# Second-level Strassen for product 4 of the second matmul, with the weight-sum preparation, the interleaved job schedule and the matmul1 tail rearranged

A Trainium2 kernel in Tile, reviewed for correctness before it was run.

## The reference

~~~python
import numpy as np
def setup_inputs():
    batch, seq_len, hidden_dim = 8, 1024, 1024
    intermediate_dim = 4 * hidden_dim
    return {
        "x": np.random.randn(batch, seq_len, hidden_dim).astype(np.float32),
        "w1": np.random.randn(hidden_dim, intermediate_dim).astype(np.float32),
        "w2": np.random.randn(intermediate_dim, hidden_dim).astype(np.float32),
    }
def reference(x: np.ndarray, w1: np.ndarray, w2: np.ndarray) -> np.ndarray:
    h = x @ w1
    h = 0.5 * h * (1 + np.tanh(np.sqrt(2 / np.pi) * (h + 0.044715 * h ** 3)))
    return (h @ w2).astype(np.float32)
import numpy as _np_drawn
_drawn = setup_inputs
def setup_inputs():
    _np_drawn.random.seed(129880786)
    return _drawn()
~~~

## The kernel before

This version passed the check below.

~~~python
from contextlib import ExitStack
import concourse.bass as bass
import concourse.tile as tile
from concourse import bass_utils, mybir
from concourse.masks import make_identity
from concourse._compat import with_exitstack
F32 = mybir.dt.float32
DT = mybir.dt.float16
GT = mybir.dt.float16
GELU = mybir.ActivationFunctionType.Gelu_apprx_tanh
ADD = mybir.AluOpType.add
SUB = mybir.AluOpType.subtract
P = 128
B_TERMS = {
    1: ("11", SUB, "22"),
    2: ("11", None, None),
    3: ("12", ADD, "22"),
    4: ("21", ADD, "11"),
    5: ("22", None, None),
    6: ("11", ADD, "12"),
    7: ("21", ADD, "22"),
}
A_TERMS = {
    1: ("11", "22"),
    2: ("21", "22"),
    3: ("11", None),
    4: ("22", None),
    5: ("12", "11"),
    6: ("21", "11"),
    7: ("12", "22"),
}
SUMS = (4, 1, 3, 7, 6)
PLAIN = (2, 5)
BLOCKS = ("21", "11", "22", "12")
MADE_INNER = (6, 7)
FROM_2 = (2,)
IN_M1 = ({}, {2: (5, 0), 8: (5, 1)}, {0: (1, 0), 2: (1, 1), 4: (3, 0), 6: (3, 1)})
INNER = MADE_INNER + FROM_2 + (1, 3, 5)
IN_PLACE = (6, 7)
ORDER = (4, 5, 1, 2, 3, 7, 6)
FILL = (
    {(3, 2): 1, (3, 3): 2, (6, 0): 2, (6, 1): 1, (6, 2): 2, (6, 3): 2},
    {(7, 2): 1, (7, 3): 1, (3, 0): 1, (3, 1): 1, (3, 2): 1, (3, 3): 2, (6, 0): 1, (6, 1): 1, (6, 2): 2, (6, 3): 2},
)
W_TERMS = {1: "11", 2: "21", 3: "22"}
W_SUMS = {1: (5, "12", SUB, "11"), 2: (6, "22", SUB, 1), 3: (7, "22", SUB, "12"), 4: (4, "21", SUB, 2)}
S_TERMS = {1: "11", 2: "12", 4: "22"}
S_SUMS = {1: (5, "21", ADD, "22"), 2: (6, 1, SUB, "11"), 3: (7, "11", SUB, "21"), 4: (3, "12", SUB, 2)}
EARLY = ((1, "11"), (1, "21"), (2, "11"), (2, "21"), (6, "11"), (6, "21"))
W_ORDER = (1, 2, 6, 5, 7, 3, 4)
def slots(table):
    return {(int(k[0]), int(k[1])): v.split() for k, v in (row.split(":") for row in table.split(";"))}
FILL_2 = slots("""00:x122 x112 a11 a12 a13 a14 x222 x212 x622 x612 x621 x611
    ;11:x522;13:a21;14:a22;15:a23;16:a24;17:x521
    ;21:u0 u1;23:a31 u2;24:a32;25:a33;26:a34;27:u3 x511
    ;31:x512;32:d11;33:a51;34:a52;35:a53;36:a54;37:d22 d21 d12
    ;51:e11 e22;53:a61 e21;54:a62;55:a63;56:a64;57:e12 x721
    ;61:x722 x711;62:x712 m11;63:a71;64:a72;65:a73 m22;66:a74;67:m21 m12
    ;71:f11 f12;72:f21 f22;73:n5;74:n1;75:n2;76:n7;77:n6""".replace("\n    ", ""))
@with_exitstack
def kernel_body(
    ctx: ExitStack,
    tc: tile.TileContext,
    x: bass.AP,
    w1: bass.AP,
    w2: bass.AP,
    out: bass.AP,
):
    nc = tc.nc
    x2 = x.flatten_outer_dims()
    out2 = out.flatten_outer_dims()
    T, H = x2.shape
    _, I = w1.shape
    _, O = w2.shape
    SB = 1024
    HT = SB // 2
    NSB = T // SB
    KH = H // P // 2
    NI = I // P // 2
    OH = O // 2
    NQ = HT // P
    QC = 4
    QW = QC * P
    HALF = QC * OH // 2
    up = ctx.enter_context(tc.tile_pool(name="up", bufs=26))
    gp = ctx.enter_context(tc.tile_pool(name="gp", bufs=1))
    gcp = ctx.enter_context(tc.tile_pool(name="gcp", bufs=4))
    tp = ctx.enter_context(tc.tile_pool(name="tp", bufs=10))
    consts = ctx.enter_context(tc.tile_pool(name="consts", bufs=1))
    dram = ctx.enter_context(tc.tile_pool(name="dram", bufs=1, space=bass.MemoryType.DRAM))
    xdram = ctx.enter_context(tc.tile_pool(name="xdram", bufs=2, space=bass.MemoryType.DRAM))
    pp = ctx.enter_context(tc.tile_pool(name="pp", bufs=8, space=bass.MemoryType.PSUM))
    w1v = w1.rearrange("(k p) (b i) -> b p k i", p=P, b=2)
    w2v = w2.rearrange("(a c p) (b o) -> b a p c o", a=2, p=P, b=2)
    w1_d = [dram.tile([P, 7, KH * QW], DT, name=f"w1_d{q}") for q in range(NI // QC)]
    raw_d = [dram.tile([P, 4, KH * QW], DT, name=f"raw_d{q}") for q in range(NI // QC)]
    in_d = {m: dram.tile([P, 4, NI // 2, OH // 2], DT, name=f"in_d{m}") for m in INNER}
    w2_d = [dram.tile([P, 7, QC * OH], DT, name=f"w2_d{q}") for q in range(NI // QC)]
    raw2_d = [dram.tile([P, 4, QC * OH], DT, name=f"raw2_d{q}") for q in range(NI // QC)]
    def psum():
        return pp.tile([P, HT], F32, name="ps")
    def temp():
        return tp.tile([P, HT], F32, name="tmp")
    def unit(rows, cols):
        return up.tile([P, rows, cols], DT, name="u")
    def tt(out, in0, in1, op, pin=False):
        i = nc.vector.tensor_tensor(out=out, in0=in0, in1=in1, op=op)
        if pin:
            tc.keep_in_program_order(i)
    def chunks(t):
        return t.rearrange("p o (c n) -> p o c n", c=QC)
    def flat(t):
        return t.rearrange("p a b -> p (a b)")
    def load_in_order(out, in_, **kw):
        return tc.keep_in_program_order(nc.sync.dma_start(out=out, in_=in_, **kw))
    def act_copy(out, in_):
        tc.keep_in_program_order(nc.scalar.copy(out=out, in_=in_))
    def pool_copy(out, in_):
        pool_last[0] = nc.gpsimd.tensor_copy(out=out, in_=in_)
    pool_last = [None]
    def columns(t, c, n=1):
        h, c = divmod(c, 2)
        return t[:, h * KH:(h + 1) * KH, c * P:(c + n) * P]
    gelu_last = [None]
    def cast_in(dst, src, cast, staged=False, view=lambda st: st):
        if staged:
            st = up.tile([P] + list(src.shape[1:]), F32, name="u")
        else:
            st = gcp.tile([P] + list(src.shape[1:]), F32, name="gc")
        load_in_order(st, src)
        cast(out=dst, in_=view(st))
    class MadeQuad:
        def __init__(self, q, first, store):
            self.q, self.first, self.store, self.ops = q, first, store, {}
            self.raw = {f"{a}{b}": unit(2 * KH, 2 * P) for b in (1, 2) for a in (2, 1)}
            for m in PLAIN:
                self.ops[m] = self.raw[B_TERMS[m][0]]
            if not first:
                for b, t in self.raw.items():
                    nc.sync.dma_start(out=flat(t), in_=raw_d[q][:, BLOCKS.index(b), :])
        def load(self):
            for b, t in self.raw.items():
                k0 = (int(b[0]) - 1) * KH
                halves = t.rearrange("p (h k) n -> p k h n", h=2)
                for k in range(0, KH, 2):
                    cast_in(
                        halves[:, k:k + 2],
                        w1v[int(b[1]) - 1, :, k0 + k:k0 + k + 2, self.q * QW:(self.q + 1) * QW],
                        nc.scalar.copy if k else pool_copy,
                        view=lambda st: st.rearrange("p k (h n) -> p k h n", h=2),
                    )
        def load_cols(self, c, n):
            cs = slice(c * P, (c + n) * P)
            kn = 2 * KH // n
            for b in range(2):
                cast = pool_copy if b and c else nc.scalar.copy
                for k in range(2 * KH - kn, -1, -kn):
                    st = gcp.tile([P, kn, n * P], F32, name="gc")
                    load_in_order(st, w1v[b, :, k:k + kn, cs])
                    for a in range(k // KH, (k + kn) // KH):
                        cast(
                            out=columns(self.raw[f"{a + 1}{b + 1}"], c, n),
                            in_=st[:, a * KH - k:(a + 1) * KH - k, :],
                        )
            return c, n
        def sum(self, m, cols=None, pin=False):
            u, op, v = B_TERMS[m]
            if m not in self.ops:
                self.ops[m] = unit(2 * KH, 2 * P)
            out, in0, in1 = (
                t if cols is None else columns(t, *cols)
                for t in (self.ops[m], self.raw[u], self.raw[v])
            )
            tt(out, in0, in1, op, pin or not self.first)
            if self.store:
                self.stored = nc.gpsimd.dma_start(out=w1_d[self.q][:, m - 1, :], in_=flat(self.ops[m]))
        def chunk(self, m, c):
            return columns(self.ops[m], c % QC)
        def keep_raw(self):
            for b, t in self.raw.items():
                load_in_order(raw_d[self.q][:, BLOCKS.index(b), :], flat(t))
    def stored(d, raw, m):
        return raw[:, BLOCKS.index(B_TERMS[m][0]), :] if m in PLAIN else d[:, m - 1, :]
    class StoredHalf:
        def __init__(self, i):
            q, h = divmod(i, 2)
            self.ops = {}
            n = KH * 2 * P
            for k, m in enumerate(ORDER):
                if k % 2 == 0:
                    two = up.tile([P, 2, KH, 2 * P], DT, name="u")
                self.ops[m] = two[:, k % 2]
                nc.sync.dma_start(
                    out=self.ops[m].rearrange("p k n -> p (k n)"),
                    in_=stored(w1_d[q], raw_d[q], m)[:, h * n:(h + 1) * n],
                )
        def chunk(self, m, c):
            return self.ops[m][:, :, c % 2 * P:(c % 2 + 1) * P]
    def load_pieces(m):
        pieces = []
        for q in range(NI // QC):
            pieces.append(unit(2, HALF))
            nc.sync.dma_start(out=flat(pieces[q]), in_=stored(w2_d[q], raw2_d[q], m))
        return pieces
    class XOps(dict):
        def __init__(self, blocks):
            self.blocks = blocks
            self[3], self[4] = blocks["11"], blocks["22"]
        def make(self, *ms, cols=slice(None), pin=False, over=False):
            for m in ms:
                u, v = A_TERMS[m]
                if m not in self:
                    self[m] = self.blocks[u] if over and m in IN_PLACE else unit(KH, HT)
                tt(self[m][:, :, cols], self.blocks[u][:, :, cols], self.blocks[v][:, :, cols], SUB, pin)
    def x_blocks():
        return {b: unit(KH, HT) for b in ("22", "21", "12", "11")}
    def keep_clock(bank, n):
        for _ in range(n):
            tc.keep_in_program_order(
                nc.tensor.matmul(bank, lhsT=idle[:, :P], rhs=idle, start=True, stop=True)
            )
    def x_first():
        identity = consts.tile([P, P], F32, name="identity")
        make_identity(nc, identity)
        idle_bank = psum()
        keep_clock(idle_bank, 7)
        blocks = x_blocks()
        xs = XOps(blocks)
        for a in (1, 0):
            for q in range(NQ):
                r0 = a * HT + q * P
                xn = up.tile([P, 2, HT], F32, name="u")
                load_in_order(flat(xn), x2[r0:r0 + P, :])
                for k in (1, 0):
                    ps = psum()
                    for j in range(KH):
                        nc.tensor.matmul(
                            ps[:, j * P:(j + 1) * P],
                            lhsT=xn[:, k, j * P:(j + 1) * P],
                            rhs=identity,
                            is_transpose=True,
                            start=(j == 0),
                            stop=(j == KH - 1),
                        )
                    nc.scalar.copy(
                        out=blocks[f"{a + 1}{k + 1}"][:, :, q * P:(q + 1) * P],
                        in_=ps.rearrange("p (j t) -> p j t", t=P),
                    )
                keep_clock(idle_bank, 2 if a else (1, 1, 1, 12)[q])
                if a == 0 and q == 1:
                    xs.make(5, 1, 7, 6, cols=slice(0, HT // 2))
            if a:
                xs.make(2)
        return xs
    def x_cast(s, after, rows=range(0, SB, P), xb=None):
        if xb is None:
            xb = xdram.tile([SB, H], DT, name="xb")
        with tc.issue_after(after.ins):
            for q in rows:
                nc.gpsimd.dma_start(out=xb[q:q + P, :], in_=x2[s * SB + q:s * SB + q + P, :])
        return xb
    def x_cast_paced(s, g_chunk, q, xb):
        mark = nc.gpsimd.tensor_copy(out=pace, in_=g_chunk[:, :2])
        return x_cast(s, mark, range(q * P, (q + 2) * P, P), xb)
    def x_transpose(xb, dma, blocks=None, which=range(4)):
        blocks = blocks or x_blocks()
        for b, t in [list(blocks.items())[i] for i in which]:
            a, k = int(b[0]) - 1, int(b[1]) - 1
            for j in range(KH):
                dma(
                    t[:, j, :],
                    xb[a * HT:(a + 1) * HT, (k * KH + j) * P:(k * KH + j + 1) * P],
                    transpose=True,
                )
        return blocks
    def matmul1(xs, sb, quads):
        g = {b: gp.tile([P, NI, HT], GT, name=f"g{b}") for b in ("11", "12", "21", "22")}
        def product(bank, w, m, first, last):
            source, c = w
            ops = source.chunk(m, c)
            for k in range(KH):
                nc.tensor.matmul(
                    bank,
                    lhsT=ops[:, k, :],
                    rhs=xs[m][:, k, :],
                    start=(first and k == 0),
                    stop=(k == KH - 1),
                    skip_group_check=not first,
                )
        def gelu(b, c, src):
            gelu_last[0] = nc.scalar.activation(out=g[b][:, c, :], in_=src, func=GELU)
        late = None
        def finish(c, w, q, s2):
            product(q, w, 6, False, True)
            c22 = temp()
            tt(c22, q, s2, ADD)
            gelu("22", c, c22)
        more, splits = [], []
        xb = [None]
        early = {1: {}, 2: {}, 6: {}}
        blocks = None
        def ahead(q, step):
            if q == NI // QC:
                return
            if step == 0:
                quad = MadeQuad(q, sb == 0, sb == 1)
                quads.append(quad)
                if sb == 0:
                    quad.load()
                    quads[q - 1].keep_raw()
            for m in ((), (4,), (1, 3), (7, 6))[step]:
                quads[q].sum(m)
        if sb == 0:
            quads.append(MadeQuad(0, True, False))
            rest = slice(HT // 2, HT)
            xs.make(5, cols=rest)
            cs = quads[0].load_cols(0, 1)
            quads[0].sum(4, cs)
            for m in (1, 3, 7, 6):
                if m != 3:
                    xs.make(m, cols=rest)
                quads[0].sum(m, cs)
            for c, n in ((1, 1), (2, 2)):
                more.append(quads[0].load_cols(c, n))
        for c in range(NI):
            q, j = divmod(c, QC)
            if sb > 1:
                if c % 2 == 0:
                    quads += [StoredHalf(i) for i in range(len(quads), min(c // 2 + 3, NI // 2))]
                w = quads[c // 2], c
            else:
                if j == 0:
                    ahead(q + 1, 0)
                w = quads[q], c
            pb, qb = psum(), psum()
            product(pb, w, 4, True, False)
            v = temp()
            nc.scalar.copy(out=v, in_=pb)
            product(qb, w, 5, True, False)
            u = temp()
            tt(u, v, qb, SUB)
            if late is not None:
                finish(*late)
            rb = psum()
            product(rb, w, 1, True, False)
            s = temp()
            tt(s, u, rb, ADD)
            if sb == 0 and c < 2:
                for m in SUMS:
                    quads[0].sum(m, more[c], True)
            product(pb, w, 2, False, True)
            gelu("21", c, pb)
            s2 = temp()
            tt(s2, s, pb, SUB)
            product(qb, w, 3, False, False)
            gelu("12", c, qb)
            product(rb, w, 7, False, True)
            c11 = temp()
            tt(c11, u, rb, ADD)
            gelu("11", c, c11)
            late = (c, w, qb, s2)
            if sb < 2 and j:
                ahead(q + 1, j)
            if sb < 3:
                if c in IN_M1[sb]:
                    splits += split_in_m1(*IN_M1[sb][c])
                while splits and sb == 2:
                    splits.pop(0)()
                if c in (5, 6, 7, 8, 11, 12, 13, 14) and sb == 1:
                    splits.pop(0)()
            if 1 < sb < NSB - 1:
                if c in (1, 3, 5, 7):
                    xb[0] = x_cast_paced(sb + 1, g["12"][:, c, :], c - 1, xb[0])
                if c == 9:
                    blocks = x_blocks()
                if c > 8 and c % 2:
                    x_transpose(xb[0], load_in_order, blocks, range((c - 9) // 2, (c - 7) // 2))
            if sb > 1 and c >= NI - len(EARLY):
                m, b = EARLY[c - NI + len(EARLY)]
                gu, gv = (inner_block(g[t], b) for t in A_TERMS[m])
                early[m][b] = gu if m in IN_PLACE else unit(NI // 2, HT // 2)
                nc.gpsimd.tensor_tensor(out=early[m][b], in0=gu, in1=gv, op=SUB)
        finish(*late)
        return g, early, None if blocks is None else XOps(blocks)
    def store(sb, b, q, src, **kw):
        r0 = sb * SB + (int(b[0]) - 1) * HT + q * P
        o0 = (int(b[1]) - 1) * OH
        return nc.gpsimd.dma_start(out=out2[r0:r0 + P, o0:o0 + OH], in_=src, **kw)
    def store_quarter(sb, o, b, src):
        r0 = sb * SB + (int(o[0]) - 1) * HT + (int(b[0]) - 1) * HT // 2
        o0 = (int(o[1]) - 1) * OH + (int(b[1]) - 1) * OH // 2
        rows = out2[r0:r0 + HT // 2, o0:o0 + OH // 2].rearrange("(i p) n -> p i n", p=P)
        return nc.sync.dma_start(out=rows, in_=src)
    def store_rows(sb, o, a, src, **kw):
        r0 = sb * SB + (int(o[0]) - 1) * HT + a * HT // 2
        o0 = (int(o[1]) - 1) * OH
        rows = out2[r0:r0 + HT // 2, o0:o0 + OH].rearrange("(i p) n -> p i n", p=P)
        return nc.gpsimd.dma_start(out=rows, in_=src, **kw)
    def matmul2_made(sb, g, keep_w1, xb):
        raw = {b: [] for b in BLOCKS}
        sums = {}
        def late_copy(out, in_):
            with tc.issue_after(gelu_last[0].ins):
                nc.scalar.copy(out=out, in_=in_)
        def bring(bs, cast, staged):
            for q in range(NI // QC):
                for b in bs:
                    t = unit(2, HALF)
                    raw[b].append(t)
                    if sb:
                        load_in_order(flat(t), raw2_d[q][:, BLOCKS.index(b), :])
                        continue
                    for j in range(0, QC, 2):
                        c = q * QC + j
                        cast_in(
                            chunks(t)[:, :, j:j + 2, :],
                            w2v[int(b[1]) - 1, int(b[0]) - 1, :, c:c + 2, :],
                            cast,
                            staged,
                            view=lambda st: st.rearrange("p c (o n) -> p o c n", o=2),
                        )
                if q == 0 and keep_w1 is not None and "11" in bs:
                    keep_w1()
        def keep(bs):
            if sb == 0:
                for b in bs:
                    for q in range(NI // QC):
                        load_in_order(raw2_d[q][:, BLOCKS.index(b), :], flat(raw[b][q]))
        def start(m, over=None):
            sums[m] = raw[over] if over else [unit(2, HALF) for _ in range(NI // QC)]
        def add(m, q):
            u, op, v = B_TERMS[m]
            t = sums[m][q]
            tt(t, raw[u][q], raw[v][q], op, m != 4)
            if sb:
                n = HALF if m in MADE_INNER and q < 2 else 2 * HALF
                nc.gpsimd.dma_start(out=w2_d[q][:, m - 1, :n], in_=flat(t)[:, :n])
        def pieces(m):
            return raw[B_TERMS[m][0]] if m in PLAIN else sums[m]
        def copy_out(b, q, ps):
            c = temp()
            nc.scalar.copy(out=c, in_=ps)
            return store(sb, b, q, c), c
        u, c21, at = {}, {}, {}
        d = halves()[1]
        pb, qb, rb = [], [], []
        bring(("11", "21"), pool_copy, False)
        start(4)
        for q in range(NI // QC):
            add(4, q)
        def out21(q):
            at[q], c21[q] = copy_out("21", q, pb[q])
        def minus5(q):
            tt(u[q], u[q], qb[q], SUB, True)
            tt(d[q], u[q], c21[q], SUB, True)
        def plus1(q):
            tt(d[q], d[q], rb[q], ADD, True)
        def out11(q):
            tt(u[q], u[q], rb[q], ADD, True)
            store(sb, "11", q, u[q])
        def out12(q):
            copy_out("12", q, qb[q])
        def out22(q):
            tt(d[q], d[q], qb[q], ADD, True)
            at["last"] = store(sb, "22", q, d[q])
        steps = []
        for m, banks, first, sum_m, over, post in (
            (2, pb, False, None, None, out21),
            (5, qb, True, 1, None, minus5),
            (1, rb, True, 7, "21", plus1),
            (7, rb, False, 3, "22", out11),
            (3, qb, False, 6, "11", out12),
            (6, qb, False, None, None, out22),
        ):
            steps += [(m, q, banks, first, sum_m, over, post) for q in range(NQ)]
        ops = {}
        def prepare(i):
            if i >= len(steps):
                return
            m, q, banks, first, sum_m, over, _ = steps[i]
            if sum_m is not None:
                if q == 0:
                    start(sum_m, over)
                add(sum_m, q)
            ops[i] = operand2(g, m, q, True)
        fill = [lambda m=m: xs.make(m, pin=True, over=True) for m in (5, 1, 2, 7, 6)]
        if sb:
            fill = split_jobs(7, lambda: sums[7]) + fill + split_jobs(6, lambda: sums[6])
        else:
            fill += [lambda m=m: quad.sum(m) for m in SUMS]
        for i in range(2):
            prepare(i)
        if sb:
            for m in FROM_2:
                for job in split_jobs(m, lambda: pieces(m)):
                    job()
        for q, ps in product2(g, 4, pieces(4), pb, True, True):
            u[q] = temp()
            nc.vector.tensor_copy(out=u[q], in_=ps)
        bring(("22",), late_copy, True)
        bring(("12",), late_copy, True)
        keep(("21", "22", "11", "12"))
        for i, (m, q, banks, first, _, _, post) in enumerate(steps):
            prepare(i + 2)
            if first:
                banks.append(psum())
            matmuls2(banks[q], ops[i], pieces(m), first)
            post(q)
            if (m, q) == (2, 1) and sb == 0:
                xb = x_cast(sb + 1, at[1])
            if (m, q) == (5, NQ - 1):
                xs = XOps(x_transpose(xb, load_in_order))
            if (m, q) == (3, 1) and sb == 0:
                quad = MadeQuad(0, False, True)
            if (m, q) == (6, 0) and sb:
                quad = StoredHalf(0)
            for _ in range(FILL[sb].get((m, q), 0)):
                fill.pop(0)()
        while fill:
            fill.pop(0)()
        return xs, [quad]
    def split_jobs(m, pieces):
        t = {}
        def operand(v, h):
            if isinstance(v, int):
                return t[v][:, h * QC:(h + 1) * QC, :]
            k, b = int(v[0]) - 1, int(v[1]) - 1
            return chunks(pieces()[2 * k + h])[:, b]
        def make(n):
            _, u, op, v = W_SUMS[n]
            t[n] = unit(NI // 2, OH // 2)
            for h in range(2):
                tt(t[n][:, h * QC:(h + 1) * QC, :], operand(u, h), operand(v, h), op, True)
            nc.gpsimd.dma_start(out=in_d[m][:, n - 1], in_=t[n])
        return [lambda n=n: make(n) for n in W_SUMS]
    def split_in_m1(m, h):
        raw, t = [], {}
        pool, name = (gcp, "gc") if m == 5 else (up, "u")
        for k in range(2):
            raw.append(pool.tile([P, 2, HALF], DT, name=name))
            q = 2 * k + h
            nc.sync.dma_start(out=flat(raw[k]), in_=stored(w2_d[q], raw2_d[q], m))
        def make(n):
            _, u, op, v = W_SUMS[n]
            if n % 2:
                t["two"] = pool.tile([P, 2, HALF], DT, name=name)
            t[n] = t["two"][:, (n + 1) % 2]
            in0, in1 = (
                t[b] if isinstance(b, int) else raw[int(b[0]) - 1][:, int(b[1]) - 1] for b in (u, v)
            )
            if m == 5:
                tt(t[n], in0, in1, op, True)
            else:
                nc.gpsimd.tensor_tensor(out=t[n], in0=in0, in1=in1, op=op)
            nc.gpsimd.dma_start(
                out=in_d[m][:, n - 1, h * QC:(h + 1) * QC, :].rearrange("p c n -> p (c n)"), in_=t[n]
            )
        return [lambda n=n: make(n) for n in W_SUMS]
    def inner_block(t, b):
        a, k = int(b[0]) - 1, int(b[1]) - 1
        return t[:, k * NI // 2:(k + 1) * NI // 2, a * HT // 2:(a + 1) * HT // 2]
    def quarter(acc, b):
        a, o = int(b[0]) - 1, int(b[1]) - 1
        return acc[a][:, :, o * OH // 2:(o + 1) * OH // 2]
    def pair(t):
        return t.rearrange("p (i n) -> p i n", i=2)
    class Inner:
        def __init__(self, m, g, rows=lambda a, t: None, part=lambda b, t: None, base=None, x=()):
            self.m, self.rows, self.part, self.base = m, rows, part, base
            self.u, self.v = (None if b is None else g[b] for b in A_TERMS[m])
            self.x, self.s, self.y = dict(x), {}, {}
            if self.v is None:
                self.x = {b: inner_block(self.u, b) for b in BLOCKS}
        def load(self):
            for j in W_ORDER:
                self.y[j] = unit(NI // 2, OH // 2)
                if j not in W_TERMS:
                    n = next(n for n in W_SUMS if W_SUMS[n][0] == j)
                    nc.sync.dma_start(out=self.y[j], in_=in_d[self.m][:, n - 1])
                else:
                    self.load_raw(j)
        def load_raw(self, j):
            k, b = (int(d) - 1 for d in W_TERMS[j])
            for h in range(2):
                d = stored(w2_d[2 * k + h], raw2_d[2 * k + h], self.m)
                nc.sync.dma_start(
                    out=self.y[j][:, h * QC:(h + 1) * QC, :].rearrange("p c n -> p (c n)"),
                    in_=d[:, b * HALF:(b + 1) * HALF],
                )
        def make_x(self, b):
            self.x[b] = inner_block(self.u, b) if self.m in IN_PLACE else unit(NI // 2, HT // 2)
            tt(self.x[b], inner_block(self.u, b), inner_block(self.v, b), SUB, True)
        def make(self, n):
            j, u, op, v = S_SUMS[n]
            self.s[n] = gcp.tile([P, NI // 2, HT // 2], GT, name="gc")
            in0, in1 = (self.s[t] if isinstance(t, int) else self.x[t] for t in (u, v))
            tt(self.s[n], in0, in1, op, True)
        def multiply(self, j, bank, first):
            t = self.x[S_TERMS[j]] if j in S_TERMS else next(
                self.s[n] for n in S_SUMS if S_SUMS[n][0] == j
            )
            for i in range(2):
                for c in range(NI // 2):
                    tc.keep_in_program_order(nc.tensor.matmul(
                        bank[:, i * OH // 2:(i + 1) * OH // 2],
                        lhsT=t[:, c, i * P:(i + 1) * P],
                        rhs=self.y[j][:, c, :],
                        start=(first and i == 0 and c == 0),
                        stop=(c == NI // 2 - 1),
                        skip_group_check=not first or i > 0,
                    ))
        def steps(self, into):
            a, b, c = psum(), psum(), psum()
            for n, (j, bank, first, out, adds) in enumerate((
                (1, a, True, "11", ()),
                (2, b, True, None, ("11",)),
                (6, a, False, "12", ()),
                (5, c, True, None, ("12",)),
                (7, a, False, "22", (("22", c),)),
                (3, b, True, None, ("12",)),
                (4, a, False, "21", ()),
            ), 1):
                self.multiply(j, bank, first)
                if out is not None:
                    t = quarter(into, out)
                    if self.base is None:
                        act_copy(t, pair(bank))
                    else:
                        tt(t, quarter(self.base, out), pair(bank), ADD, True)
                for o in adds:
                    o, ps = o if isinstance(o, tuple) else (o, bank)
                    t = quarter(into, o)
                    tt(t, t, pair(ps), ADD, True)
                for o, at in (("11", 2), ("22", 5), ("12", 6), ("21", 7)):
                    if n == at:
                        self.part(o, quarter(into, o))
                if n > 5:
                    self.rows(n - 6, into[n - 6])
                yield n
    def operand2(g, m, q, pin=False):
        u, v = A_TERMS[m]
        cols = slice(q * P, (q + 1) * P)
        if v is None:
            return g[u][:, :, cols]
        a = gcp.tile([P, NI, P], GT, name="gc")
        tt(a, g[u][:, :, cols], g[v][:, :, cols], SUB, pin)
        return a
    def matmuls2(bank, a, pieces, first, cs=range(NI), pin=False):
        for c in cs:
            i = nc.tensor.matmul(
                pair(bank),
                lhsT=a[:, c, :],
                rhs=chunks(pieces[c // QC])[:, :, c % QC, :],
                start=(first and c == 0),
                stop=(c == NI - 1),
                skip_group_check=not first,
            )
            if pin:
                tc.keep_in_program_order(i)
    def product2(g, m, pieces, banks, first, by_chunk=False):
        if first:
            banks.extend(psum() for _ in range(NQ))
        if by_chunk:
            for c0 in range(0, NI, QC):
                for q in range(NQ):
                    matmuls2(banks[q], operand2(g, m, q), pieces, first, range(c0, c0 + QC))
                    if c0 + QC == NI:
                        yield q, banks[q]
            return
        for q in range(NQ):
            matmuls2(banks[q], operand2(g, m, q), pieces, first)
            yield q, banks[q]
    def half():
        return up.tile([P, 2, OH], F32, name="u")
    def halves():
        tiles = [half(), half()]
        return tiles, [tiles[q // 2][:, q % 2, :] for q in range(NQ)]
    def matmul2(sb, g, early, nxt):
        end = sb == NSB - 1
        u2, u = halves()
        into = {}
        def out(o, **kw):
            return lambda a, t: store_rows(sb, o, a, t, **kw)
        products = {
            1: Inner(1, g, x=early[1]),
            2: Inner(2, g, out("21", accum_op=ADD), x=early[2]),
            3: Inner(3, g),
            5: Inner(5, g),
            6: Inner(6, g, out("22", accum_op=ADD), x=early[6]),
        }
        if end:
            products[7] = Inner(7, g, part=lambda b, t: store_quarter(sb, "11", b, t), base=u2)
        else:
            products[7] = Inner(7, g, out("11", accum_op=ADD))
        def post4(q, ps):
            act_copy(u[q], ps)
            store(sb, "21", q, u[q])
        def add(o, m, b, op):
            t = quarter(o, b)
            tt(t, t, quarter(into[m], b), op, True)
        def run(key):
            for job in FILL_2.get(key, ()):
                kind, b = job[0], job[1:]
                m, i, a = int(b[0]), b[1:], int(b[0]) - 1
                if kind == "x" and i not in products[m].x:
                    products[m].make_x(i)
                elif kind == "a":
                    products[m].make(int(i))
                elif kind == "u":
                    tt(u[m], u[m], into[1][m // 2][:, m % 2, :], ADD, True)
                elif kind == "d":
                    add(into[1], 2, b, SUB)
                elif kind == "e":
                    add(into[1], 3, b, ADD)
                    if b in ("21", "12"):
                        store_rows(sb, "22", a, into[1][a])
                elif kind == "m":
                    add(u2, 5, b, SUB)
                    if b in ("21", "12") and not end:
                        store_rows(sb, "11", a, u2[a])
                elif kind == "f":
                    add(into[3], 5, b, ADD)
                    if b in ("22", "12"):
                        store_rows(sb, "12", a, into[3][a])
                elif kind == "n" and nxt is not None:
                    nxt.make(m, pin=True, over=True)
        def claim():
            t = half()
            act_copy(t[:, 0, :1], warm)
            return t
        order = (4, 1, 2, 3, 5, 6, 7)
        pieces = load_pieces(4)
        run((0, 0))
        for m, after in zip(order, order[1:] + (None,)):
            if m in products:
                into[m] = [claim(), claim()]
            if after is not None:
                products[after].load()
            if m in products:
                for n in products[m].steps(into[m]):
                    run((m, n))
                continue
            for q in range(NQ):
                ps = psum()
                matmuls2(ps, operand2(g, m, q), pieces, True, pin=True)
                post4(q, ps)
    idle = consts.tile([P, HT], DT, name="idle")
    nc.vector.memset(idle, 0.0)
    warm = consts.tile([P, 1], F32, name="warm")
    pace = consts.tile([P, 2], DT, name="pace")
    nc.vector.memset(warm, 0.0)
    nc.scalar.activation(out=warm, in_=warm, func=GELU)
    xs, quads = x_first(), []
    for sb in range(NSB):
        g, early, nxt = matmul1(xs, sb, quads)
        if sb < 2:
            xb = x_cast(sb + 1, quads[2].stored) if sb else None
            xs, quads = matmul2_made(sb, g, None if sb else quads[-1].keep_raw, xb)
            continue
        matmul2(sb, g, early, nxt)
        if nxt is not None:
            xs, quads = nxt, [StoredHalf(0)]
_INS = ['x', 'w1', 'w2']
_OUTS = [((8, 1024, 1024), 'float32')]
def kernel(**inputs):
    import numpy as _np
    import concourse.bacc as _bacc
    import concourse.tile as _tile
    from concourse import mybir as _mybir
    from concourse.bass_utils import run_bass_kernel_spmd as _run
    nc = _bacc.Bacc("TRN2", target_bir_lowering=False, num_devices=1)
    arrays, args = {}, []
    for name in _INS:
        a = _np.ascontiguousarray(inputs[name])
        if a.dtype.kind in "iu":
            a = a.astype(_np.int64)
        arrays[f"in_{name}_dram"] = a
        args.append(nc.dram_tensor(f"in_{name}_dram", a.shape, _mybir.dt.from_np(a.dtype), kind="ExternalInput").ap())
    for i, (shape, dtype) in enumerate(_OUTS):
        dt = _mybir.dt.from_np(_np.dtype(dtype))
        args.append(nc.dram_tensor(f"out_{i}_dram", shape, dt, kind="ExternalOutput").ap())
    with _tile.TileContext(nc) as tc:
        kernel_body(tc, *args)
    r = _run(nc, [arrays], core_ids=[0])
    got = tuple(r.results[0][f"out_{i}_dram"] for i in range(len(_OUTS)))
    return got[0]
~~~

## The change

From super-block 2 on, all seven outer products of the second matmul are to run as inner seven-multiplication products, so product 4 no longer runs as plain matmuls. Its inner weight sums are made in super-block 1's `matmul2_made` (`FROM_2 = (4,)`). Those of product 2 move into super-block 1's `matmul1` beside product 5's, using the small `gcp` pool. One of product 4's activation sums is made early on GpSimd, `FILL_2` is respaced around the longer product, and `finish` of the last chunk is moved ahead of its product 7.

~~~diff
--- before.py
+++ after.py
@@ -32,11 +32,11 @@
 SUMS = (4, 1, 3, 7, 6)
 PLAIN = (2, 5)
 BLOCKS = ("21", "11", "22", "12")
 MADE_INNER = (6, 7)
-FROM_2 = (2,)
-IN_M1 = ({}, {2: (5, 0), 8: (5, 1)}, {0: (1, 0), 2: (1, 1), 4: (3, 0), 6: (3, 1)})
-INNER = MADE_INNER + FROM_2 + (1, 3, 5)
+FROM_2 = (4,)
+IN_M1 = ({}, {1: (5, 0), 5: (5, 1), 8: (2, 0), 12: (2, 1)}, {0: (1, 0), 2: (1, 1), 4: (3, 0), 6: (3, 1)})
+INNER = (1, 2, 3, 4, 5, 6, 7)
 IN_PLACE = (6, 7)
 ORDER = (4, 5, 1, 2, 3, 7, 6)
 FILL = (
     {(3, 2): 1, (3, 3): 2, (6, 0): 2, (6, 1): 1, (6, 2): 2, (6, 3): 2},
@@ -49,14 +49,15 @@
 EARLY = ((1, "11"), (1, "21"), (2, "11"), (2, "21"), (6, "11"), (6, "21"))
 W_ORDER = (1, 2, 6, 5, 7, 3, 4)
 def slots(table):
     return {(int(k[0]), int(k[1])): v.split() for k, v in (row.split(":") for row in table.split(";"))}
-FILL_2 = slots("""00:x122 x112 a11 a12 a13 a14 x222 x212 x622 x612 x621 x611
-    ;11:x522;13:a21;14:a22;15:a23;16:a24;17:x521
-    ;21:u0 u1;23:a31 u2;24:a32;25:a33;26:a34;27:u3 x511
-    ;31:x512;32:d11;33:a51;34:a52;35:a53;36:a54;37:d22 d21 d12
-    ;51:e11 e22;53:a61 e21;54:a62;55:a63;56:a64;57:e12 x721
-    ;61:x722 x711;62:x712 m11;63:a71;64:a72;65:a73 m22;66:a74;67:m21 m12
+FILL_2 = slots("""00:a41 a42 x122 x112
+    ;42:a44;43:a11;44:a12;45:a13;46:a14;47:x222
+    ;11:x212;13:a21;14:a22;15:a23;16:a24;17:x622
+    ;21:u11 u12;22:x612;23:a31 u21;24:a32;25:a33;26:a34;27:u22 x522
+    ;31:x521 x511;32:x512;33:a51;34:a52;35:a53;36:a54;37:d11 d22
+    ;51:d21 d12;52:e11;53:a61 e22;54:a62 e21;55:a63;56:a64 e12;57:x721
+    ;61:x722;62:x711;63:a71 x712;64:a72;65:a73 m11;66:a74 m22;67:m21 m12
     ;71:f11 f12;72:f21 f22;73:n5;74:n1;75:n2;76:n7;77:n6""".replace("\n    ", ""))
 @with_exitstack
 def kernel_body(
     ctx: ExitStack,
@@ -195,14 +196,8 @@
                     in_=stored(w1_d[q], raw_d[q], m)[:, h * n:(h + 1) * n],
                 )
         def chunk(self, m, c):
             return self.ops[m][:, :, c % 2 * P:(c % 2 + 1) * P]
-    def load_pieces(m):
-        pieces = []
-        for q in range(NI // QC):
-            pieces.append(unit(2, HALF))
-            nc.sync.dma_start(out=flat(pieces[q]), in_=stored(w2_d[q], raw2_d[q], m))
-        return pieces
     class XOps(dict):
         def __init__(self, blocks):
             self.blocks = blocks
             self[3], self[4] = blocks["11"], blocks["22"]
@@ -353,8 +348,10 @@
             s2 = temp()
             tt(s2, s, pb, SUB)
             product(qb, w, 3, False, False)
             gelu("12", c, qb)
+            if c == NI - 1:
+                finish(c, w, qb, s2)
             product(rb, w, 7, False, True)
             c11 = temp()
             tt(c11, u, rb, ADD)
             gelu("11", c, c11)
@@ -365,10 +362,11 @@
                 if c in IN_M1[sb]:
                     splits += split_in_m1(*IN_M1[sb][c])
                 while splits and sb == 2:
                     splits.pop(0)()
-                if c in (5, 6, 7, 8, 11, 12, 13, 14) and sb == 1:
-                    splits.pop(0)()
+                for _ in range((c > 2) + (c > 13) if sb == 1 else 0):
+                    if splits:
+                        splits.pop(0)()
             if 1 < sb < NSB - 1:
                 if c in (1, 3, 5, 7):
                     xb[0] = x_cast_paced(sb + 1, g["12"][:, c, :], c - 1, xb[0])
                 if c == 9:
@@ -379,9 +377,12 @@
                 m, b = EARLY[c - NI + len(EARLY)]
                 gu, gv = (inner_block(g[t], b) for t in A_TERMS[m])
                 early[m][b] = gu if m in IN_PLACE else unit(NI // 2, HT // 2)
                 nc.gpsimd.tensor_tensor(out=early[m][b], in0=gu, in1=gv, op=SUB)
-        finish(*late)
+            if sb > 1 and c == NI - 2:
+                early[4] = gcp.tile([P, NI // 2, HT // 2], GT, name="gc")
+                u, v = (inner_block(g["22"], b) for b in ("11", "21"))
+                nc.gpsimd.tensor_tensor(out=early[4], in0=u, in1=v, op=SUB)
         return g, early, None if blocks is None else XOps(blocks)
     def store(sb, b, q, src, **kw):
         r0 = sb * SB + (int(b[0]) - 1) * HT + q * P
         o0 = (int(b[1]) - 1) * OH
@@ -534,9 +535,9 @@
             nc.gpsimd.dma_start(out=in_d[m][:, n - 1], in_=t[n])
         return [lambda n=n: make(n) for n in W_SUMS]
     def split_in_m1(m, h):
         raw, t = [], {}
-        pool, name = (gcp, "gc") if m == 5 else (up, "u")
+        pool, name = (gcp, "gc") if m in (2, 5) else (up, "u")
         for k in range(2):
             raw.append(pool.tile([P, 2, HALF], DT, name=name))
             q = 2 * k + h
             nc.sync.dma_start(out=flat(raw[k]), in_=stored(w2_d[q], raw2_d[q], m))
@@ -547,9 +548,9 @@
             t[n] = t["two"][:, (n + 1) % 2]
             in0, in1 = (
                 t[b] if isinstance(b, int) else raw[int(b[0]) - 1][:, int(b[1]) - 1] for b in (u, v)
             )
-            if m == 5:
+            if m in (2, 5):
                 tt(t[n], in0, in1, op, True)
             else:
                 nc.gpsimd.tensor_tensor(out=t[n], in0=in0, in1=in1, op=op)
             nc.gpsimd.dma_start(
@@ -676,26 +677,24 @@
         tiles = [half(), half()]
         return tiles, [tiles[q // 2][:, q % 2, :] for q in range(NQ)]
     def matmul2(sb, g, early, nxt):
         end = sb == NSB - 1
-        u2, u = halves()
         into = {}
         def out(o, **kw):
             return lambda a, t: store_rows(sb, o, a, t, **kw)
         products = {
+            4: Inner(4, g, out("21")),
             1: Inner(1, g, x=early[1]),
             2: Inner(2, g, out("21", accum_op=ADD), x=early[2]),
             3: Inner(3, g),
             5: Inner(5, g),
             6: Inner(6, g, out("22", accum_op=ADD), x=early[6]),
         }
+        products[4].s[3] = early[4]
         if end:
-            products[7] = Inner(7, g, part=lambda b, t: store_quarter(sb, "11", b, t), base=u2)
+            products[7] = Inner(7, g, part=lambda b, t: store_quarter(sb, "11", b, t))
         else:
             products[7] = Inner(7, g, out("11", accum_op=ADD))
-        def post4(q, ps):
-            act_copy(u[q], ps)
-            store(sb, "21", q, u[q])
         def add(o, m, b, op):
             t = quarter(o, b)
             tt(t, t, quarter(into[m], b), op, True)
         def run(key):
@@ -706,19 +705,19 @@
                     products[m].make_x(i)
                 elif kind == "a":
                     products[m].make(int(i))
                 elif kind == "u":
-                    tt(u[m], u[m], into[1][m // 2][:, m % 2, :], ADD, True)
+                    add(into[4], 1, b, ADD)
                 elif kind == "d":
                     add(into[1], 2, b, SUB)
                 elif kind == "e":
                     add(into[1], 3, b, ADD)
                     if b in ("21", "12"):
                         store_rows(sb, "22", a, into[1][a])
                 elif kind == "m":
-                    add(u2, 5, b, SUB)
+                    add(into[4], 5, b, SUB)
                     if b in ("21", "12") and not end:
-                        store_rows(sb, "11", a, u2[a])
+                        store_rows(sb, "11", a, into[4][a])
                 elif kind == "f":
                     add(into[3], 5, b, ADD)
                     if b in ("22", "12"):
                         store_rows(sb, "12", a, into[3][a])
@@ -728,23 +727,18 @@
             t = half()
             act_copy(t[:, 0, :1], warm)
             return t
         order = (4, 1, 2, 3, 5, 6, 7)
-        pieces = load_pieces(4)
+        products[4].load()
         run((0, 0))
         for m, after in zip(order, order[1:] + (None,)):
-            if m in products:
-                into[m] = [claim(), claim()]
+            into[m] = [claim(), claim()]
             if after is not None:
                 products[after].load()
-            if m in products:
-                for n in products[m].steps(into[m]):
-                    run((m, n))
-                continue
-            for q in range(NQ):
-                ps = psum()
-                matmuls2(ps, operand2(g, m, q), pieces, True, pin=True)
-                post4(q, ps)
+            if m == 7 and end:
+                products[7].base = into[4]
+            for n in products[m].steps(into[m]):
+                run((m, n))
     idle = consts.tile([P, HT], DT, name="idle")
     nc.vector.memset(idle, 0.0)
     warm = consts.tile([P, 1], F32, name="warm")
     pace = consts.tile([P, 2], DT, name="pace")
~~~

## The check

The check is the build for the chip, then a run in the instruction-level simulator with its race detector on. The run must end, and the outputs must be finite and agree with the reference within bounds. The ways it can end:

A. it passes
B. a data race: two accesses to the same memory (SBUF, PSUM or DRAM) that nothing orders, a PSUM bank conflict among them
C. a semaphore race: a wait that different increments can meet, or an increment or clear that is not ordered with a wait and can change what the wait sees
D. deadlock or hang: instructions wait on each other for ever, whether the build finds the cycle, the simulator stops, or the run times out
E. NaN or inf turns up in an output or on the way
F. wrong values: finite, but they differ from the reference by more than the check allows
G. a read of memory that was never written or still holds another tile's data, or an access out of bounds
H. the build refuses the kernel: no space, an operand or instruction that the hardware rules do not allow, or a check of the builder such as low-precision accumulation
I. the chip stops the program with an error

## The review, before the run

**Least trusted place: the split jobs in `matmul1` at sb = 1.** `split_in_m1` now takes `gcp` for m in (2, 5), and that pool still has `bufs=4`. Each call uses four "gc" tiles: `raw[0]` and `raw[1]`, written by DMA at the call, then one `two` written by job n=1 and another by job n=3.

Trace of sb = 1, where the split is added before the pop in each trip:
- c=1: split (5,0). `raw0` and `raw1` take slots 1 and 2.
- c=3: n=1 writes `two_a`, slot 3.
- c=4: n=2 writes the other half of `two_a`.
- c=5: split (5,1) is traced first. Its `raw0'` takes slot 4 and its `raw1'` needs a fifth slot. Only then is n=3 of (5,0) popped, and its `two_b` also needs a slot.

What could free a slot for `raw1'`:
- `raw0` is read by n=3 (`"22", SUB, "12"`).
- `raw1` is read by n=3 and n=4.
- `two_a` is read by n=4 (`"21", SUB, 2`).
- `raw0'` is read only by the (5,1) jobs, which come later.

n=3 cannot run without `two_b`, whose first write follows `raw1'` in code order for the same tag. n=4 writes the second half of `two_b`. So `raw1'` waits for n=3 and n=3 waits behind `raw1'`. Giving the last slot to whichever tile asks does not help, because `raw0'` already holds it.

The old schedule avoided this. It popped at c = 5, 6, 7, 8 and added (5,1) at c=8, so `two_b` already had its slot. n=3 had released `raw0`, and n=4 needed no new slot. The new schedule repeats the fault later: (2,0) is added at c=8, before n=2 of (5,1).

**A second fault, hidden behind the first.** Four splits make 16 jobs. `(c > 2) + (c > 13)` gives 13 + 2 = 15 pops over c = 0..15. The job left over is n=4 of (2,1), and nothing drains `splits` after the loop. With `FROM_2 = (4,)` nothing else writes `in_d[2]`. So `in_d[2][:, 3, 4:8, :]` stays unwritten, and `Inner(2).load` reads it into `y[4]` from sb = 2 on. A kernel that did build would still read that unwritten block for the "21" quarter of product 2.

**Checked and found safe**
- `in_d[4]`: `split_jobs(4)` runs after `add(4, q)` filled `sums[4]`, and takes as many `up` tiles as the old m=2 jobs.
- `split_in_m1(2, h)` reads `raw2_d`, which `keep` wrote in sb = 0.
- `early[4]` at c=14 reads g["22"] chunks 0..7 only, long finished. It computes "11" − "21", which matches `S_SUMS[3]`.
- `u, v` are overwritten there only after their last use in the trip.
- Product 4's "gc" tiles are early[4], a41, a42 and a44, which makes four. a11 to a14 follow the multiplies that release them one by one.
- `finish` at c=15: gelu "12" reads `qb` before product 6 accumulates into it. The result no longer depends on a call after the loop.
- `rows` of product 4 fires at n=6 and n=7, when the quarters of each row are complete. The plain store to "21" is traced before product 2's accumulate.
- `into[4]` replaces `u2`: `u11 u12 u21 u22` come after product 1's matching quarters, and the `m` jobs after product 5's. `base` is set before product 7's steps.
- SBUF size is unchanged. All new tiles are 4 KiB per partition, and the inner PSUM outputs keep their bank shape.
- Numerics: one more inner Strassen level in fp16 for product 4, of the same kind as the other six, so a small added error.

The slot cycle appears while the build schedules the kernel, before any simulated read of the unwritten block.

Chances: A 2%, B 1%, C 1%, D 84%, E 5%, F 1%, G 4%, H 2%, I 0%.

Forecast: D

## The result

The version deadlocked.

~~~text
DeadlockException: Deadlock detected!
Tile gc_2312 (needed by I-2313, InstDMACopy from kernel.py::543) is waiting for a slot of tag 'gc' (without tag= or offset=, a tile's tag is its name) of pool 'gcp' (bufs=4); all of that tag's slots are held by gc_2090, gc_2092, gc_2200, gc_2310.
If the tiles on a line above must be live at the same time, raise bufs= for their tag or give some of them another tag.
  line 776, in kernel: with _tile.TileContext(nc) as tc:
~~~

## The repair

A later version passed the same check. Against the failing version:

~~~diff
--- before.py
+++ after.py
@@ -34,7 +34,7 @@
 BLOCKS = ("21", "11", "22", "12")
 MADE_INNER = (6, 7)
 FROM_2 = (4,)
-IN_M1 = ({}, {1: (5, 0), 5: (5, 1), 8: (2, 0), 12: (2, 1)}, {0: (1, 0), 2: (1, 1), 4: (3, 0), 6: (3, 1)})
+IN_M1 = ({}, {1: (5, 0), 5: (5, 1), 8: (2, 0), 11: (2, 1)}, {0: (1, 0), 2: (1, 1), 4: (3, 0), 6: (3, 1)})
 INNER = (1, 2, 3, 4, 5, 6, 7)
 IN_PLACE = (6, 7)
 ORDER = (4, 5, 1, 2, 3, 7, 6)
@@ -363,9 +363,8 @@
                     splits += split_in_m1(*IN_M1[sb][c])
                 while splits and sb == 2:
                     splits.pop(0)()
-                for _ in range((c > 2) + (c > 13) if sb == 1 else 0):
-                    if splits:
-                        splits.pop(0)()
+                for _ in range(2 if sb == 1 and c > 2 and c % 3 < 2 and splits else 0):
+                    splits.pop(0)()
             if 1 < sb < NSB - 1:
                 if c in (1, 3, 5, 7):
                     xb[0] = x_cast_paced(sb + 1, g["12"][:, c, :], c - 1, xb[0])
~~~

## Which parts matter

Each of these was run through the same check:

- only the part of the repair at lines 37 to 37 (from `IN_M1 = ({}, {1: (5, 0), 5: (5, 1), 8: (2, 0), 12: (2, 1)}, {0: (1, 0)`) of the failing version: deadlocked, as before
- only the part of the repair at lines 366 to 368 (from `for _ in range((c > 2) + (c > 13) if sb == 1 else 0):`) of the failing version: passed the check

## Why

**The fault.** In super-block 1, `matmul1` traces the loads of weight split (5,1) while split (5,0) still needs one more `gc` slot. Two lines set this order: `{1: (5, 0), 5: (5, 1), ...}` in `IN_M1`, and `for _ in range((c > 2) + (c > 13) if sb == 1 else 0):`, which pops one job per trip from c=3 to c=13. Pool `gcp` has `bufs=4`, and each split uses four tiles: `raw[0]`, `raw[1]`, a `two` first written by job n=1, and a second `two` first written by job n=3.

**Code order up to the stop:**
- c=1: `raw[0]` and `raw[1]` of (5,0).
- c=3: job n=1, first `two`.
- c=4: job n=2, other half of that `two`.
- c=5: `raw[0]` of (5,1), then `raw[1]` of (5,1). Only after these come job n=3, with the second `two`, and at c=6 job n=4.

**Matching the message.** Tiles and instructions appear to share one counter (`gc_2312`, `I-2313`). A trip of this loop traces 28 matmuls, 10 vector and scalar instructions and 9 tiles, 47 in all, plus the `ahead` work.
- `gc_2090` and `gc_2092` are taken as the raws of (5,0), the second one's DMA being 2093.
- Trips 2 and 3 add 47 + 6 each, so the next number is 2200, the first `two`.
- Job n=1 takes two more. Trip 4 adds 47 + 8, job n=2 adds 2, and trip 5 adds 47 + 3.
- The next number is 2310, `raw[0]` of (5,1). `gc_2312` is then its `raw[1]`.

The four holders all precede the waiter. The jobs that would release them do not:
- `raw[0]` of (5,0) is last read by n=3, and `raw[1]` and the first `two` by n=4.
- `raw[0]` of (5,1) is read only by the (5,1) jobs, which come later still.
- n=3 writes a fresh `two`, first written after `gc_2312`, and no slot is free for it either. n=4 writes that same `two`.

So the waiting load depends on n=3, and n=3 depends on a slot that cannot come before the load's. The same order recurs at c=8, where (2,0) is loaded before job n=2 of (5,1).

The earlier passing schedule ran n=3 at c=7, before (5,1) was added at c=8. Only n=4 remained, and it needs no new slot.

**The repair.** The pop loop decides: alone it passed. It pops two jobs at c=3, 4, 6, 7, 9, 10, 12 and 13. All four jobs of a split are therefore traced before the next split's first tile, and each release precedes the tile that needs it. This cures the order; it does not silence a check.

The `IN_M1` change from 12 to 11 alone deadlocked as before, since it leaves c=5 untouched. With the new pop loop it is not needed: (2,1) may load at c=12, because the split is added before that trip's pops.

**A second defect, behind the first.** The failing loop pops 13 + 2 = 15 of 16 jobs, and `splits` is local to the call. Job n=4 of (2,1) would be dropped, leaving `in_d[2][:, 3, 4:8, :]` unwritten for `Inner.load` to read. The new loop pops all 16. What that gap alone would produce is not run.

**Not settled.** Whether a larger `bufs` for `gcp` would fit, or remove this deadlock, is not run.

## On a chip

The deadlock is found while the kernel is built, on leaving the `TileContext`, so no program reaches a chip; this rests on the tool's message. If the schedule alone were cured and the sixteenth job still dropped, a chip would load unwritten DRAM as half of one weight sum for product 2, and whatever that memory held would enter the output; this rests on the code and is not run.

## The review in hindsight

The review was right in letter, place and mechanism. The deciding step was the trip-by-trip slot trace: "Its `raw0'` takes slot 4 and its `raw1'` needs a fifth slot. Only then is n=3 of (5,0) popped". It then asked of each holder which job releases it, and found that every releaser comes after the waiter.

By the numbering worked out above, the tool's list agrees: two raws, one `two` and the first raw of the next split hold the slots, and the second raw waits. The comparison with the old schedule was also sound. There n=3 came before the next split, and n=4 took no new slot.

The count of 15 pops against 16 jobs holds as arithmetic. The review ranked it correctly behind the build failure, though its effect was never run.

## What to carry to other kernels

When jobs that allocate tiles are put in a queue and popped at another rate than they are added, write out per trip which tile takes a slot and which job gives it back. Where one group holds the whole pool at once, check that its remaining first writes are traced before the next group's first tile. Also compare the total of pops with the total of jobs, since jobs left in a queue after the loop are dropped silently. Changing when a later group is loaded does not help if a releasing job that itself still needs a new slot comes after the waiting load, as in the run of `IN_M1` alone.
